# Experimental GpSimd accumulating DMA of a `w_down` slice: new destination tile and new set-up before the transfer

A Trainium2 kernel in raw Bass, reviewed for correctness before it was run.

## The reference

~~~python
import math
import jax, jax.numpy as jnp
from jax import lax
import numpy as np
D_MODEL = 2048
BATCH = 1
SEQ = 256
DEPTH = 1
CHUNK = 64
EPS = 1e-6
GMLP_BLOCK = 128
GMLP_WIDTH = D_MODEL // 2
GMLP_GROUPS = 8
GMLP_GROUP_DIM = GMLP_WIDTH // GMLP_GROUPS
HEAD_DIM = 64
N_Q_HEADS = 16
N_KV_HEADS = 4
GQA_GROUP = N_Q_HEADS // N_KV_HEADS
WINDOW = 128
WINDOW_CHUNKS = WINDOW // CHUNK
Q_WIDTH = N_Q_HEADS * HEAD_DIM
KV_WIDTH = N_KV_HEADS * HEAD_DIM
N_BUCKETS = 32
MAX_DISTANCE = 128
D_FF = 4 * D_MODEL
CONV_WIDTH = 3
OFF_U = 0
OFF_V = OFF_U + GMLP_WIDTH
OFF_Q = OFF_V + GMLP_WIDTH
OFF_K = OFF_Q + Q_WIDTH
OFF_KV = OFF_K + KV_WIDTH
OFF_GA = OFF_KV + KV_WIDTH
OFF_GB = OFF_GA + D_MODEL
IN_COLS = OFF_GB + D_MODEL
kernel_name = "hybrid_gmlp_swa_sink_block"
def rms_norm(x, g):
    xf = x.astype(jnp.float32)
    y = xf * lax.rsqrt(jnp.mean(xf * xf, axis=-1, keepdims=True) + EPS)
    return (y * g.astype(jnp.float32)).astype(x.dtype)
def layer_norm(x, g, b):
    xf = x.astype(jnp.float32)
    mu = jnp.mean(xf, axis=-1, keepdims=True)
    var = jnp.mean(jnp.square(xf - mu), axis=-1, keepdims=True)
    y = (xf - mu) * lax.rsqrt(var + EPS)
    return (y * g.astype(jnp.float32) + b.astype(jnp.float32)).astype(x.dtype)
def t5_bucket(rel):
    nb = N_BUCKETS // 2
    ret = (rel > 0).astype(jnp.int32) * nb
    n = jnp.abs(rel)
    max_exact = nb // 2
    nf = jnp.maximum(n, 1).astype(jnp.float32)
    large = max_exact + (jnp.log(nf / max_exact) / math.log(MAX_DISTANCE / max_exact)
                         * (nb - max_exact)).astype(jnp.int32)
    large = jnp.minimum(large, nb - 1)
    return ret + jnp.where(n < max_exact, n, large)
def gmlp_branch(u, v, ln_v_g, ln_v_b, w_spatial, b_spatial):
    b, s, _ = v.shape
    v = layer_norm(v, ln_v_g, ln_v_b)
    vb = v.reshape(b, s // GMLP_BLOCK, GMLP_BLOCK, GMLP_GROUPS, GMLP_GROUP_DIM)
    pos = jnp.arange(GMLP_BLOCK)
    mask = (pos[None, :] // CHUNK) <= (pos[:, None] // CHUNK)
    ws = jnp.where(mask[None], w_spatial, jnp.zeros((), w_spatial.dtype))
    sp = jnp.einsum('gij,bnjgc->bnigc', ws, vb) + b_spatial.T[None, None, :, :, None]
    return u * sp.reshape(b, s, GMLP_WIDTH)
def swa_branch(q, k, v, rel_bias, sinks):
    b, s, _ = q.shape
    nc = s // CHUNK
    kw = WINDOW_CHUNKS * CHUNK
    qc = q.reshape(b, nc, CHUNK, N_KV_HEADS, GQA_GROUP, HEAD_DIM)
    pad = (WINDOW_CHUNKS - 1) * CHUNK
    def band(t):
        tp = jnp.pad(t, ((0, 0), (pad, 0), (0, 0)))
        tp = tp.reshape(b, nc + WINDOW_CHUNKS - 1, CHUNK, N_KV_HEADS, HEAD_DIM)
        parts = [tp[:, w:w + nc] for w in range(WINDOW_CHUNKS)]
        return jnp.concatenate(parts, axis=2)
    kb, vb = band(k), band(v)
    scores = jnp.einsum('bcqhgd,bckhd->bchgqk', qc, kb).astype(jnp.float32) / math.sqrt(HEAD_DIM)
    qi = jnp.arange(CHUNK)[:, None]
    kj = jnp.arange(kw)[None, :]
    rel = kj - pad - qi
    bias = rel_bias.astype(jnp.float32)[t5_bucket(rel)]
    bias = jnp.transpose(bias, (2, 0, 1)).reshape(N_KV_HEADS, GQA_GROUP, CHUNK, kw)
    scores = scores + bias[None, None]
    key_pos = jnp.arange(nc)[:, None] * CHUNK + jnp.arange(kw)[None, :] - pad
    valid = (key_pos >= 0)[None, :, None, None, None, :]
    scores = jnp.where(valid, scores, jnp.float32(-1e30))
    sink = sinks.astype(jnp.float32).reshape(N_KV_HEADS, GQA_GROUP)[None, None, :, :, None, None]
    m = jnp.maximum(jnp.max(scores, axis=-1, keepdims=True), sink)
    p = jnp.exp(scores - m)
    probs = p / (jnp.sum(p, axis=-1, keepdims=True) + jnp.exp(sink - m))
    out = jnp.einsum('bchgqk,bckhd->bcqhgd', probs.astype(v.dtype), vb)
    return out.reshape(b, s, Q_WIDTH)
def conv_ffn(h, w_up, conv_w, w_down):
    s = h.shape[1]
    up = h @ w_up
    upp = jnp.pad(up, ((0, 0), (CONV_WIDTH - 1, 0), (0, 0)))
    conv = sum(upp[:, i:i + s] * conv_w[i] for i in range(CONV_WIDTH))
    gate, val = conv[..., :D_FF], conv[..., D_FF:]
    return (jax.nn.gelu(gate, approximate=True) * val) @ w_down
def setup_inputs(seed: int = 0) -> dict:
    key = jax.random.key(seed)
    ks = jax.random.split(key, 20)
    f32 = jnp.float32
    nrm = lambda k, shp, sc: jax.random.normal(k, shp, f32) * sc
    return {
        "x": nrm(ks[0], (BATCH, SEQ, D_MODEL), 1.0),
        "ln_pre_mix": 1.0 + nrm(ks[1], (D_MODEL,), 0.05),
        "w_in": nrm(ks[2], (D_MODEL, IN_COLS), D_MODEL ** -0.5),
        "ln_v_g": 1.0 + nrm(ks[3], (GMLP_WIDTH,), 0.05),
        "ln_v_b": nrm(ks[4], (GMLP_WIDTH,), 0.02),
        "w_spatial": nrm(ks[5], (GMLP_GROUPS, GMLP_BLOCK, GMLP_BLOCK), GMLP_BLOCK ** -0.5),
        "b_spatial": 1.0 + nrm(ks[6], (GMLP_GROUPS, GMLP_BLOCK), 0.1),
        "rel_bias": nrm(ks[7], (N_BUCKETS, N_Q_HEADS), 0.2),
        "sinks": nrm(ks[8], (N_Q_HEADS,), 0.5),
        "w_a_out": nrm(ks[9], (GMLP_WIDTH, D_MODEL), GMLP_WIDTH ** -0.5),
        "w_b_out": nrm(ks[10], (Q_WIDTH, D_MODEL), Q_WIDTH ** -0.5),
        "w_o": nrm(ks[11], (D_MODEL, D_MODEL), D_MODEL ** -0.5),
        "ln_post_mix": 1.0 + nrm(ks[12], (D_MODEL,), 0.05),
        "ln_pre_ffn": 1.0 + nrm(ks[13], (D_MODEL,), 0.05),
        "w_up": nrm(ks[14], (D_MODEL, 2 * D_FF), D_MODEL ** -0.5),
        "conv_w": nrm(ks[15], (CONV_WIDTH, 2 * D_FF), CONV_WIDTH ** -0.5),
        "w_down": nrm(ks[16], (D_FF, D_MODEL), D_FF ** -0.5),
        "ln_post_ffn": 1.0 + nrm(ks[17], (D_MODEL,), 0.05),
    }
def reference(x, ln_pre_mix, w_in, ln_v_g, ln_v_b, w_spatial, b_spatial, rel_bias, sinks,
              w_a_out, w_b_out, w_o, ln_post_mix, ln_pre_ffn, w_up, conv_w, w_down,
              ln_post_ffn):
    for _ in range(DEPTH):
        h = rms_norm(x, ln_pre_mix)
        proj = h @ w_in
        z = jax.nn.gelu(proj[..., OFF_U:OFF_Q], approximate=True)
        u, v_sg = z[..., :GMLP_WIDTH], z[..., GMLP_WIDTH:]
        q = proj[..., OFF_Q:OFF_K]
        k = proj[..., OFF_K:OFF_KV]
        v = proj[..., OFF_KV:OFF_GA]
        gate_a = jax.nn.sigmoid(proj[..., OFF_GA:OFF_GB])
        gate_b = jax.nn.sigmoid(proj[..., OFF_GB:])
        y_a = gmlp_branch(u, v_sg, ln_v_g, ln_v_b, w_spatial, b_spatial) @ w_a_out
        y_b = swa_branch(q, k, v, rel_bias, sinks) @ w_b_out
        mix = (gate_a * y_a + gate_b * y_b) @ w_o
        x = x + rms_norm(mix, ln_post_mix)
        h2 = rms_norm(x, ln_pre_ffn)
        x = x + rms_norm(conv_ffn(h2, w_up, conv_w, w_down), ln_post_ffn)
    return x
_drawn_inputs = setup_inputs
def setup_inputs(seed=0):
    import zlib
    import numpy as np
    out = dict(_drawn_inputs(seed))
    spreads = {}
    factors = {'ln_v_b': 5.617, 'sinks': 8.0}
    for name, (base, spread) in spreads.items():
        noise = np.random.default_rng([zlib.crc32(name.encode()), seed]).standard_normal(out[name].shape)
        drawn = base * np.exp(spread * noise) if base else spread * noise
        out[name] = __import__('jax').numpy.asarray(drawn.astype(out[name].dtype))
    for name, factor in factors.items():
        out[name] = (out[name] * factor).astype(out[name].dtype)
    return out
~~~

## The kernel before

This version passed the check below.

Parts that the change does not touch are left out, as marked.

~~~python
import math
from contextlib import ExitStack
import concourse.bass as bass
from concourse import mybir
ALU = mybir.AluOpType
ACT = mybir.ActivationFunctionType
AX = mybir.AxisListType
F32 = mybir.dt.float32
F32R = mybir.dt.float32r
P = 128
S = 256
T = S // P
D = 2048
KD = D // P
GW = 1024
G8 = GW // P
CHUNK = 64
HD = 64
HQ = 16
HKV = 4
REP = HQ // HKV
QW = HQ * HD
KVW = HKV * HD
BUCKETS = 32
FF = 4 * D
EPS = 1e-6
OFF_V = GW
OFF_Q = 2 * GW
OFF_GA = OFF_Q + QW + 2 * KVW
REL = 192
UNIT = 2048
HALF = UNIT // 2
RAW = 4
RING = 4
GC = 256
SW = 1024
N_VSG = 0
N_QKV = N_VSG + KD
N_U = N_QKV + 2 * 2 * (QW + 2 * KVW) // GC
N_GATE = N_U + 2 * 2 * GW // GC
N_Y = N_GATE + 2 * 2 * 2 * D // GC
N_WO = N_Y + 2 * 2 * D // GC
N_UP = N_WO + 2 * KD
N_DOWN = N_UP + 2 * 2 * 2 * FF // GC
N_END = N_DOWN + 2 * FF // P
G_QKV = 0
G_U = G_QKV + (QW + 2 * KVW) // GC
G_GATE = G_U + GW // GC
G_Y = G_GATE + 2 * D // GC
G_UP = G_Y + 2 * D // GC
G_END = G_UP + 2 * FF // GC
XPIECES = ((0, 1), (1, 2), (2, 3), (3, 4), (4, 8), (8, 16))
def block_program(nc, x, x_t, pre_gains, w_in, ln_v_g, ln_v_b, w_spatial, b_spatial, rel_bias, sinks, w_a_out, w_b_out,
                  w_o, ln_post_mix, w_up, conv_w, w_down, ln_post_ffn, bucket_onehot, out):
    x = x.rearrange("b s d -> (b s) d")
    out = out.rearrange("b s d -> (b s) d")
    bias_rows = nc.dram_tensor("bias_rows", (CHUNK, HQ * REL), F32, kind="Internal").ap()
    def by_ktile(w):
        return w.rearrange("(k p) c -> p k c", p=P)
    w_in, w_a_out, w_b_out, w_o, w_up, w_down = (by_ktile(w) for w in (w_in, w_a_out, w_b_out, w_o, w_up, w_down))
    with ExitStack() as ctx:
        def sb(name, shape, dt=F32):
            return ctx.enter_context(nc.sbuf_tensor(name, shape, dt))
        def sem(name):
            return ctx.enter_context(nc.semaphore(name))
# ... lines 66 to 101 left out
        pT = region(22656, REP, P)
        q_st = region(23168, 2, P)
        k_st = region(23424, P + CHUNK)
        v_st = region(23616, 2, HD)
# ... lines 106 to 133 left out
        s_hi, s_lo = forms[:, 7168:7680], forms[:, 7680:8192]
        a_parts = sb("a_parts", [P, 2, 3 * P], F32R)
        a_hi, a_lo = a_parts[:, 0, :], a_parts[:, 1, :]
        s123 = convw[:].rearrange("p i t -> p (i t)")
        s4 = rrow[:, 0:P]
# ... lines 139 to 142 left out
        EARLY = 2
        early_hi = [part_of_actT(8 + 4 * h) for h in range(EARLY)]
        early_lo = [part_of_actT(10 + 4 * h) for h in range(EARLY)]
        ps = ctx.enter_context(nc.psum_tensor("ps", [P, 8, 512], F32))
# ... lines 147 to 163 left out
        copied = sem("copied")
        summed = sem("summed")
        scaled = sem("scaled")
        pool_done = sem("pool_done")
        ident_ready = sem("ident_ready")
        warm_set = sem("warm_set")
        idle_set = sem("idle_set")
        rb_perm = sem("rb_perm")
        bias_mm = sem("bias_mm")
        bias_out = sem("bias_out")
        sq_done = sem("sq_done")
        tot_done = sem("tot_done")
        ms_done = sem("ms_done")
        rt_done = sem("rt_done")
        rs_done = sem("rs_done")
        tr_done = sem("tr_done")
        hi_split = sem("hi_split")
        lo_split = sem("lo_split")
        sink_ready = sem("sink_ready")
        k_dup = sem("k_dup")
        v_tr = sem("v_tr")
        v_cp = sem("v_cp")
        z_gelu = sem("z_gelu")
        z_step = sem("z_step")
        u_gelu = sem("u_gelu")
        staged = sem("staged")
        scored = sem("scored")
        spatial = sem("spatial")
        att = sem("att")
        exped = sem("exped")
        p_tr = sem("p_tr")
        p_cp = sem("p_cp")
        pv_mm = sem("pv_mm")
        pv_out = sem("pv_out")
        sp_step = sem("sp_step")
        br_hi = sem("br_hi")
        br_lo = sem("br_lo")
        sig_done = sem("sig_done")
        y_step = sem("y_step")
        tile0_done = sem("tile0_done")
        column0_done = sem("column0_done")
        sw_out = sem("sw_out")
        x1_done = sem("x1_done")
        rrep_done = sem("rrep_done")
        rrow_tr = sem("rrow_tr")
        rrow_done = sem("rrow_done")
        normed = sem("normed")
        halo = sem("halo")
        conv_step = sem("conv_step")
        gelu_done = sem("gelu_done")
        ff_done = sem("ff_done")
        form_summed = sem("form_summed")
        form_hi = sem("form_hi")
        form_lo = sem("form_lo")
        test_sem = sem("test_sem")
        test_dma = sem("test_dma")
        v_staged = sem("v_staged")
        u_copied = sem("u_copied")
        u_summed = sem("u_summed")
        u_rounded = sem("u_rounded")
        u_rest = sem("u_rest")
        c_summed = sem("c_summed")
        fin = sem("fin")
        MIX_IN, LNV, MIX_OUT, FFN_IN, FFN_OUT = 0, 2, 4, 6, 8
        SWEEP_MIX, SWEEP_FFN = 10, 14
        ZSUM, ZNEG = 18, 20
        LAST_SQ, LAST_SUM = (22, 23), (24, 25)
        WARM, WARM_OUT = 28, 29
        ROOT, RECIP = 32, 64
        MAX, TOP, SHIFT, SINKEXP, SUM, DEN, RDEN = range(7)
        ATT = (10, 9)
        SHIFTED = (6, 5)
        XC = 512
        WARM_PASSES = 9
        SUMS, HALVES_HI = 7, 7
        FREED = (-5, -4, -3, -2)
        GROUPS = ((FF // P // 2 - RAW) // 3, (FF // P // 2 - 2 * RAW) // 3)
        LEFT = (RAW + 3 * GROUPS[0]) * 2 - (FF // P - 8)
        class Group:
            def __init__(self, sweep, g):
                unit = RAW + 3 * g
                self.k = 2 * unit
                self.before = N_DOWN + FF // P * sweep + 2 * unit
                self.freed = self.before - (3 if g == 0 else 5)
                self.slots = [(unit + x) % RAW for x in range(3)]
                self.landed = [16 * ((self.before // 2 + x) // RAW + 1) for x in range(3)]
                self.forms = GROUPS[0] * sweep + g
                self.first = g == 0
        CONV = 6
        YS = 3
        def head_at(i):
            return i // REP * REP + i % 2 * 2 + i % REP // 2
        def att_base(kv, n):
            return kv * sum(ATT) + n * ATT[0]
        block = ctx.enter_context(nc.Block())
        @block.sync
        def _(sp):
            def load(m, slot, src):
                if not (isinstance(m, int) and m == 0):
                    sp.wait_ge(lo_ready, 8 * m + (2 * slot - 6))
                dst = raw[:, slot, :].rearrange("p (k c) -> p k c", k=src.shape[1])
                sp.dma_start(dst, src).then_inc(raw_landed[slot], 16)
            def load_x(i):
                k0, k1 = XPIECES[i]
                sp.dma_start(xT[:, k0:k1, :], x_t[:, k0:k1, :]).then_inc(x_landed[i], 16)
            def units_a(m, w, c0, c1):
                for s in range(RAW):
                    load(m, s, w[:, s % 2 * 8:s % 2 * 8 + 8, bass.ds((c0, c1)[s // 2], GC)])
            def units_b(m, w, i, c0):
                for s in range(RAW):
                    load(m, s, w[:, bass.ds(8 * i + 2 * s, 2), c0:c0 + SW])
            load_x(0)
            for c in range(2):
                sp.dma_start(raw[:, 0, c * 512:(c + 1) * 512], w_in[:, 0, OFF_V + c * 512:OFF_V + (c + 1) * 512])\
                  .then_inc(first_half_landed[c], 16)
            load_x(1)
            for c, landed in enumerate((second_half_landed, raw_landed[0])):
                sp.dma_start(raw[:, 0, HALF + c * 512:HALF + (c + 1) * 512],
                             w_in[:, 1, OFF_V + c * 512:OFF_V + (c + 1) * 512]).then_inc(landed, 16)
            for k, landed in ((2, third_half_landed), (3, raw_landed[1])):
                load_x(k)
                sp.dma_start(raw[:, 1, k % 2 * HALF:(k % 2 + 1) * HALF], w_in[:, k, OFF_V:OFF_V + SW]).then_inc(landed, 16)
            load_x(4)
            for s in (2, 3):
                load(0, s, w_in[:, 2 * s:2 * s + 2, OFF_V:OFF_V + SW])
            load_x(5)
            for s in range(RAW):
                load(1, s, w_in[:, 8 + 2 * s:10 + 2 * s, OFF_V:OFF_V + SW])
                if s == 1:
                    sp.dma_start(xn, x.rearrange("(t p) d -> p t d", p=P)).then_inc(x_rows_landed, 16)
            sp.dma_start(relb[:], rel_bias).then_inc(small["relb"], 16)
            sp.dma_start(onehot[:], bucket_onehot).then_inc(small["onehot"], 16)
            sp.dma_start(sink_nat[:], sinks.partition_broadcast(P)).then_inc(small["sink"], 16)
            sp.dma_start(wsT, w_spatial).then_inc(small["ws"], 16)
            sp.dma_start(convw[:], conv_w).then_inc(small["convw"], 16)
            sp.dma_start(lnvg, ln_v_g.partition_broadcast(P)).then_inc(small["lnvg"], 16)
            sp.dma_start(lnvb, ln_v_b.partition_broadcast(P)).then_inc(small["lnvb"], 16)
            sp.dma_start(bsp, b_spatial.partition_broadcast(P)).then_inc(small["bsp"], 16)
            for base, turns, off in ((N_QKV // 8, (QW + 2 * KVW) // (2 * GC), OFF_Q),
                                     (N_U // 8, GW // (2 * GC), 0), (N_GATE // 8, 2 * D // (2 * GC), OFF_GA)):
                with sp.Fori(0, turns) as i:
                    units_a(i + base, w_in, i * (2 * GC) + off, i * (2 * GC) + (off + GC))
            with sp.Fori(0, D // (2 * GC)) as i:
                for s in range(RAW):
                    load(i + N_Y // 8, s, (w_a_out, w_b_out)[s % 2][:, :, bass.ds(i * (2 * GC) + s // 2 * GC, GC)])
            for sweep in range(2):
                for i in range(KD // 8):
                    units_b(N_WO // 8 + sweep * (KD // 8) + i, w_o, i, sweep * SW)
            for s in range(RAW):
                sp.wait_ge(lo_ready, N_UP + 2 * s - 6)
                both = w_up[:, 4 * s:4 * s + 4, :].rearrange("p k (g c) -> p g k c", g=2)[:, :, :, 0:GC]
                sp.dma_start(raw[:, s, :].rearrange("p (g k c) -> p g k c", g=2, k=4), both).then_inc(raw_landed[s], 16)
            with sp.Fori(1, FF // GC) as i:
                units_a(i + N_UP // 8, w_up, i * GC, i * GC + FF)
            for sweep in range(2):
                with sp.Fori(0, FF // P // 8) as i:
                    units_b(i + (N_DOWN // 8 + sweep * (FF // P // 8)), w_down, i, sweep * SW)
            pieces = [(0, 0, SW), (0, SW, D)] + [(1, c, c + SW // 2) for c in range(0, D, SW // 2)]
            for i, (t, c0, c1) in enumerate(pieces):
                sp.wait_ge(fin, i + 1)
                sp.dma_start(out[t * P:(t + 1) * P, c0:c1], x1[:, t, c0:c1]).then_inc(out_stored, 16)
            sp.wait_ge(out_stored, 16 * len(pieces))
        @block.gpsimd
        def _(pool):
            pool.memset(stat[:, WARM:WARM + 1], 1.0).then_inc(warm_set, 1)
            pool.memset(ident[:], 0.0).then_inc(pool_done, 1)
            pool.wait_ge(pool_done, 1)
            pool.affine_select(out=ident[:], in_=ident[:], compare_op=ALU.not_equal, fill=1.0, base=0,
                               pattern=[[-1, P]], channel_multiplier=1).then_inc(ident_ready, 1)
            pool.memset(kT[:, :, 0:CHUNK], 0.0).then_inc(pool_done, 1)
            pool.memset(vT[:, :, 0:CHUNK], 0.0).then_inc(pool_done, 1)
            pool.memset(mask0, 0.0).then_inc(pool_done, 1)
            pool.wait_ge(pool_done, 4)
            pool.memset(mask0[0:CHUNK, 0:CHUNK], -1e30).then_inc(pool_done, 1)
            pool.wait_ge(small["ws"], 16)
            pool.memset(q_st, 0.0).then_inc(test_sem, 1)
            pool.wait_ge(test_sem, 1)
            pool.dma_start(q_st, w_down[:, 0:1, 0:256].rearrange("p k (a b) -> p (k a) b", a=2), accum_op=ALU.add).then_inc(test_dma, 16)
            pool.wait_ge(test_dma, 16)
            pool.memset(wsT[CHUNK:P, :, 0:CHUNK], 0.0).then_inc(pool_done, 1)
        @block.scalar
        def _(act):
            def split(m, h, fresh=False, free=None):
                if fresh and h == 2:
                    act.wait_ge(third_half_landed, 16)
                else:
                    act.wait_ge(raw_landed[h // 2], 16 * m + 16)
                if not fresh:
                    act.wait_ge(half_used, 8 * m + (h - RING + 1 if free is None else free))
                act.activation(w_hi[:, h % RING, :], raw[:, h // 2, h % 2 * HALF:(h % 2 + 1) * HALF], ACT.Copy)\
                   .then_inc(hi_ready, 1)
            def split_xs(m, h, src, free=None):
                act.wait_ge(half_used, 8 * m + (h - RING + 1 if free is None else free))
                act.activation(xs[:, h % RING, 0, :], src, ACT.Copy)
                split(m, h, free=free)
            def copy_out(g, bank, used):
                act.wait_ge(half_used, used)
                if not (isinstance(g, int) and g == 0):
                    act.wait_ge(summed, g)
                act.activation(lo_part, ps[:, bank:bank + 2, S:2 * S], ACT.Copy).then_inc(copied, 1)
            def split_x(k):
                for i, (k0, k1) in enumerate(XPIECES):
                    if k0 == k:
                        act.wait_ge(x_landed[i], 16)
                act.activation(actT[:, k, 0, :], xT[:, k, :], ACT.Copy, scale=gvec[:, 0, k:k + 1]).then_inc(hi_split, 1)
            def split_rows(which, before, quarter):
                for k in range(4 * quarter, 4 * quarter + 4):
                    act.wait_ge(tr_done, before + k + 1)
                    act.activation(actT[:, k, 0, :], ps[:, 4 + k % 4, 0:S], ACT.Copy, scale=gvec[:, which, k:k + 1])\
                       .then_inc(hi_split, 1)
            def split_early(m, h):
                act.wait_ge(raw_landed[h // 2], 16 * m + 16)
                act.activation(early_hi[h], raw[:, h // 2, h % 2 * HALF:(h % 2 + 1) * HALF], ACT.Copy).then_inc(hi_ready, 1)
            def split_first_rows(which, before, t):
                tokens = slice(t * P, (t + 1) * P)
                for k in range(4):
                    act.wait_ge(tr_done, before + 4 * t + k + 1)
                    act.activation(actT[:, k, 0, tokens], ps[:, 4 + k, tokens], ACT.Copy, scale=gvec[:, which, k:k + 1])\
                       .then_inc(hi_split, 1)
            def square(src, junk, col, done_sem=None):
                act.activation(junk, src, ACT.Square, accum_out=stat[:, col:col + 1]).then_inc(sq_done, 1)
            def root(col, t, before):
                act.wait_ge(ms_done, before + t + 1)
                act.activation(stat[:, ROOT + col + t:ROOT + col + t + 1], stat[:, col + t:col + t + 1], ACT.Sqrt)\
                   .then_inc(rt_done, 1)
            def load_root_table(i):
                act.activation(stat[:, WARM_OUT + i:WARM_OUT + i + 1], stat[:, WARM:WARM + 1], ACT.Sqrt)
            act.dma_start(gvec[:], pre_gains).then_inc(small["gains"], 16)
            act.wait_ge(warm_set, 1)
            load_root_table(0)
            for c, ready in enumerate((first_columns_ready, hi_ready)):
                act.wait_ge(first_half_landed[c], 16)
                act.activation(w_hi[:, 0, c * 512:(c + 1) * 512], raw[:, 0, c * 512:(c + 1) * 512], ACT.Copy).then_inc(ready, 1)
            for c, (landed, ready) in enumerate(((second_half_landed, first_columns_ready), (raw_landed[0], hi_ready))):
                act.wait_ge(landed, 16)
                act.activation(w_hi[:, 1, c * 512:(c + 1) * 512], raw[:, 0, HALF + c * 512:HALF + (c + 1) * 512], ACT.Copy)\
                   .then_inc(ready, 1)
            act.wait_ge(small["gains"], 16)
            for h in (2, 3):
                split_x(h)
                split(0, h, fresh=True)
            for h, k in ((4, 4), (5, None), (6, 6), (7, None)):
                if k is not None:
                    split_x(k)
                    split_x(k + 1)
                split(0, h)
            for h, k in ((0, 8), (1, 10), (2, 12), (3, 14), (4, None), (5, None), (6, None), (7, None)):
                if k is not None:
                    split_x(k)
                    split_x(k + 1)
                split(1, h)
                if h in (3, 4):
                    act.wait_ge(x_rows_landed, 16)
                    if h == 4:
                        act.wait_ge(sq_done, 1)
                    square(xn[:, h - 3, :], xs[:].rearrange("p r a s -> p (r a s)"), MIX_IN + h - 3)
                if h == 5:
                    for t in range(T):
                        root(MIX_IN, t, 0)
            for i in range((N_U - N_QKV) // 8):
                m = i + N_QKV // 8
                for h in range(8):
                    split(m, h)
                    if i == 0 and h == 3:
                        for t in range(T):
                            act.wait_ge(rs_done, t + 1)
                            act.wait_ge(half_used, N_QKV)
                            act.activation(zv[:, t, :], ps[:, 4 + 2 * t:6 + 2 * t, :], ACT.Gelu_apprx_tanh,
                                           scale=stat[:, RECIP + MIX_IN + t:RECIP + MIX_IN + t + 1],
                                           accum_out=stat[:, ZSUM + t:ZSUM + t + 1]).then_inc(z_gelu, 1)
                    if i > 0 and h == 3:
                        copy_out(2 * i - 1, 2, 8 * m)
                    if h == 7:
                        copy_out(2 * i, 0, 8 * m + 4)
                    if i == 1 and h in (0, 1):
                        t = h
                        act.wait_ge(z_step, t + 1)
                        act.activation(xs[:, 2 * t:2 * t + 2, :, :], zv[:, t, :], ACT.Square,
                                       bias=stat[:, ZNEG + t:ZNEG + t + 1],
                                       accum_out=stat[:, LNV + t:LNV + t + 1]).then_inc(sq_done, 1)
                    if i == 1 and h == 5:
                        for t in range(T):
                            root(LNV, t, T)
                if i == 1:
                    act.wait_ge(bias_out, 1)
                    act.dma_start(bias_rows.rearrange("q (h r) -> h q r", h=HQ),
                                  biasrow[0:HQ].unsqueeze(1).broadcast_to([HQ, CHUNK, REL])).then_inc(bias_stored, 16)
                if i == 2:
                    act.wait_ge(bias_stored, 16)
                    skewed = bass.AP(tensor=bias_rows.tensor, offset=CHUNK - 1,
                                     ap=[[HQ * REL - 1, CHUNK], [REL, HQ], [1, 2 * CHUNK]])
                    for half in range(2):
                        act.dma_start(bias[half * CHUNK:(half + 1) * CHUNK], skewed).then_inc(bias_landed[half], 16)
            m = N_U // 8
            for h in range(8):
                split(m, h)
                if h == 3:
                    copy_out(G_U - 1, 2, N_U)
                if h == 7:
                    copy_out(G_U, 0, N_U + 4)
            act.wait_ge(scaled, G_U - 1)
            act.wait_ge(pool_done, 4)
            for kv in range(HKV):
                for half in range(2):
                    ins = act.activation(kT[half * HD:(half + 1) * HD, kv, CHUNK:],
                                         ksum[kv % 2 * HD:kv % 2 * HD + HD, kv // 2, :], ACT.Copy)
            ins.then_inc(k_dup, 1)
            act.wait_ge(small["sink"], 16)
            act.activation(sink[:].rearrange("p (k a b) -> p k a b", a=2, b=2),
                           sink_nat[:].rearrange("p (k b a) -> p k a b", a=2, b=2), ACT.Copy).then_inc(sink_ready, 1)
            for h in range(8):
                split(m + 1, h)
                if h == 3:
                    copy_out(G_U + 1, 2, N_U + 8)
                if h == 7:
                    copy_out(G_U + 2, 0, N_U + 12)
            def gate_turn(kv, n, first=False):
                j = 2 * kv + n
                m = j + N_GATE // 8
                for h in range(3):
                    split(m, h)
                if first:
                    act.wait_ge(v_cp, 2)
                    act.wait_ge(z_step, 4 * T)
                    act.wait_ge(pool_done, 6)
                else:
                    act.wait_ge(scored, j)
                act.activation(q_st, qT[:, bass.ds(2 * kv, 2), n * P:(n + 1) * P], ACT.Copy)
                act.activation(k_st, kT[:, kv, n * P:n * P + P + CHUNK], ACT.Copy)
                act.activation(z_st, zv[:, :, bass.ds(j * P, P)], ACT.Copy)
                act.activation(w_st, wsT[:, j, :], ACT.Copy).then_inc(staged, 1)
                split(m, 3)
                copy_out(2 * j + (G_GATE - 1), 2, 8 * m)
                if first:
                    act.wait_ge(scaled, G_GATE)
                    act.activation(uT, uT, ACT.Gelu_apprx_tanh).then_inc(u_gelu, 1)
                split(m, 4)
                split(m, 5)
                act.wait_ge(att, att_base(kv, n) + SHIFTED[n])
                act.activation(sc, sc, ACT.Exp).then_inc(exped, 1)
                act.activation(soft[:, SINKEXP, :], soft[:, SHIFT, :], ACT.Exp).then_inc(exped, 1)
                if not first:
                    act.wait_ge(pv_mm, j)
                act.activation(v_st, vband[:, 2 * n:2 * n + 2, bass.ds(kv * HD, HD)], ACT.Copy).then_inc(v_staged, 1)
                split(m, 6)
                split(m, 7)
                copy_out(2 * j + G_GATE, 0, 8 * m + 4)
                act.wait_ge(p_tr, j + 1)
                act.activation(pT, ps[:, 5, :].rearrange("p (g q) -> p g q", g=REP), ACT.Copy).then_inc(p_cp, 1)
            gate_turn(0, 0, first=True)
            gate_turn(0, 1)
            with act.Fori(1, HKV) as kv:
                for n in range(2):
# ... lines 517 to 704 left out
        def _(dve):
# ... lines 706 to 713 left out
            def add_out(g, bank, dst):
                dve.wait_ge(copied, g + 1)
                dve.tensor_tensor(dst, ps[:, bank:bank + 2, 0:S], lo_part, ALU.add).then_inc(summed, 1)
            def add_scaled(g, bank, dst):
                add_out(g, bank, dst)
                dve.wait_ge(summed, g + 1)
                dve.tensor_tensor(dst, dst, rrow[:].unsqueeze(1).broadcast_to([P, 2, S]), ALU.mult).then_inc(scaled, 1)
            def mean_square(col, width, t, sem, count):
                dve.wait_ge(sem, count)
                c = stat[:, col + t:col + t + 1]
                dve.tensor_scalar(c, c, 1.0 / width, EPS, ALU.mult, ALU.add).then_inc(ms_done, 1)
            def recip(col, t, before):
                dve.wait_ge(rt_done, before + t + 1)
# ... lines 727 to 754 left out
            def total(col, sweep_col, t, sq_before):
                dve.wait_ge(sq_done, sq_before + T + t + 1)
                dve.tensor_tensor(stat[:, col + t:col + t + 1], stat[:, sweep_col + t:sweep_col + t + 1],
                                  stat[:, sweep_col + T + t:sweep_col + T + t + 1], ALU.add).then_inc(tot_done, 1)
            dve.memset(rrow[:], 0.0).then_inc(idle_set, 1)
            dve.wait_ge(small["gains"], 16)
# ... lines 761 to 795 left out
            for i in range((N_U - N_QKV) // 8):
                m = i + N_QKV // 8
                for h in range(8):
# ... lines 799 to 811 left out
                    if i == 1 and h == 6:
                        for t in range(T):
                            recip(LNV, t, T)
                            dve.tensor_scalar(zv[:, t, :], zv[:, t, :], stat[:, ZNEG + t:ZNEG + t + 1],
                                              stat[:, RECIP + LNV + t:RECIP + LNV + t + 1], ALU.add,
                                              ALU.mult).then_inc(z_step, 1)
                    if i > 0 and h == 3:
# ... lines 819 to 836 left out
            for h in range(8):
# ... lines 838 to 845 left out
                if h == 5:
                    dve.wait_ge(small["lnvb"], 16)
                    for t in range(T):
                        dve.wait_ge(z_step, 2 * T + t + 1)
                        dve.tensor_tensor(zv[:, t, :], zv[:, t, :], lnvb, ALU.add).then_inc(z_step, 1)
                if h == 7:
                    add_scaled(G_U + 2, 0, uT[:, 4:6, :])
# ... lines 853 to 856 left out
            def gate_turn(kv, n, first=False):
# ... lines 858 to 874 left out
                dve.scalar_tensor_tensor(out=sc.rearrange("q (a b) k -> q a b k", a=2), in0=ps[:, 4:6, 0:2 * P].rearrange("q a (b k) -> q a b k", b=2),
                                         scalar=HD ** -0.5, in1=bias[:, heads, :].rearrange("q (a b) k -> q a b k", a=2),
                                         op0=ALU.mult, op1=ALU.add).then_inc(att, 1)
                at = at + 1
                if not first:
                    pv_copy(kv if n else kv - 1, 1 - n)
                if n == 0:
                    dve.wait_ge(att, at)
                    dve.tensor_tensor(sc, sc, mask0.unsqueeze(1).broadcast_to([P, REP, P]), ALU.add).then_inc(att, 1)
                    at = at + 1
                dve.wait_ge(att, at)
# ... lines 886 to 893 left out
                dve.wait_ge(exped, 2 * j + 2)
                dve.tensor_reduce(soft[:, SUM, :], sc, AX.X, ALU.add).then_inc(att, 1)
                dve.wait_ge(att, at + 5)
                dve.tensor_tensor(soft[:, DEN, :], soft[:, SUM, :], soft[:, SINKEXP, :], ALU.add).then_inc(att, 1)
                dve.wait_ge(att, at + 6)
                dve.reciprocal(soft[:, RDEN, :], soft[:, DEN, :]).then_inc(att, 1)
# ... lines 900 to 908 left out
                dve.tensor_tensor(spat, ps[:, 7, 0:S].rearrange("c (t i) -> c t i", t=T),
                                  bsp[:, j, :].unsqueeze(1).broadcast_to([P, T, P]), ALU.add).then_inc(sp_step, 1)
                dve.wait_ge(sp_step, 2 * j + 1)
                dve.tensor_tensor(uT[:, j, :].rearrange("c (t i) -> c t i", t=T),
# ... lines 913 to 918 left out
            def branch(g, bank, c, which, is_out=False):
# ... lines 920 to 925 left out
                else:
# ... lines 927 to 930 left out
                    dve.wait_ge(y_step, done + 2)
                    dve.tensor_tensor(gates[:, bass.ds(2 * c, 2), :], ysum, yprod, ALU.add).then_inc(y_step, 1)
            def y_turn(i, first=False):
                m = i + N_Y // 8
# ... lines 935 to 985 left out
            def residual(piece, t, parts=1):
# ... lines 987 to 992 left out
                for c0 in range(piece * XC, (piece + 1) * XC, width):
                    part = x1[:, t, c0:c0 + width]
                    dve.scalar_tensor_tensor(out=part, in0=part,
                                             scalar=stat[:, RECIP + MIX_OUT + t:RECIP + MIX_OUT + t + 1],
                                             in1=x2[:, t, c0:c0 + width], op0=ALU.mult, op1=ALU.add).then_inc(x1_done, 1)
            def last_out(c, dst, gains, ready, count):
                cols = slice(c * (SW // 2), (c + 1) * (SW // 2))
                dve.wait_ge(ready, count)
                dve.tensor_tensor(dst[:, cols], ps[:, 2 + c, :], gains[:, cols], ALU.mult).then_inc(sw_out, 1)
            def first_columns_mean(sweep_col, i, sq_count, tot_count):
                dve.wait_ge(sq_done, sq_count)
                part = stat[:, LAST_SUM[i]:LAST_SUM[i] + 1]
                dve.tensor_tensor(part, stat[:, sweep_col + 1:sweep_col + 2], stat[:, sweep_col + T + 1:sweep_col + T + 2],
                                  ALU.add).then_inc(tot_done, 1)
                dve.wait_ge(tot_done, tot_count)
                dve.tensor_scalar(part, part, 1.0 / D, EPS, ALU.mult, ALU.add).then_inc(tot_done, 1)
            def last_mean(col, i, sq_count, tot_count):
                dve.wait_ge(sq_done, sq_count)
                dve.wait_ge(tot_done, tot_count)
                dve.scalar_tensor_tensor(out=stat[:, col + 1:col + 2], in0=stat[:, LAST_SQ[i]:LAST_SQ[i] + 1],
                                         scalar=1.0 / D, in1=stat[:, LAST_SUM[i]:LAST_SUM[i] + 1], op0=ALU.mult,
                                         op1=ALU.add).then_inc(ms_done, 1)
            for h in range(EARLY):
                split_early(m, h)
# ... lines 1017 to 1052 left out
            def conv(g, local, it, src, dst, tile0):
# ... lines 1054 to 1062 left out
                for i in (1, 0):
                    for a in range(2):
                        dve.wait_ge(conv_step, done + (2 * (1 - i) + a + 1))
                        dve.scalar_tensor_tensor(out=dst[:, a, :], in0=src[:, a, i:i + S], scalar=w(i, a),
                                                 in1=dst[:, a, :], op0=ALU.mult, op1=ALU.add).then_inc(conv_step, 1)
            def gate_half(it, first=False):
                g = 2 * it + G_UP
# ... lines 1070 to 1107 left out
            def sum_forms(sweep, gr):
# ... lines 1109 to 1117 left out
                dve.wait_ge(raw_landed[gr.slots[2]], gr.landed[2])
                dve.tensor_tensor(s1, a21, a22, ALU.add).then_inc(form_summed, 1)
                dve.tensor_tensor(t13, quarters[:, :, 1, :], quarters[:, 0, :, :], ALU.subtract).then_inc(form_summed, 1)
                dve.wait_ge(form_summed, n + 1)
# ... lines 1122 to 1165 left out
            def sum_products(sweep):
                u = yn[sweep]
                p5, p6, p7 = (ps[:, 4 * sweep + q, :] for q in (1, 2, 3))
                dve.wait_ge(u_copied, sweep + 1)
                dve.tensor_tensor(u[:, 0, BLK:SW], p6, u[:, 0, 0:BLK], ALU.add).then_inc(u_summed, 1)
                dve.wait_ge(u_summed, 4 * sweep + 1)
                dve.tensor_tensor(u[:, 1, 0:BLK], p7, u[:, 0, BLK:SW], ALU.add).then_inc(u_summed, 1)
                dve.tensor_tensor(u[:, 0, BLK:SW], p5, u[:, 0, BLK:SW], ALU.add).then_inc(u_summed, 1)
                dve.wait_ge(u_summed, 4 * sweep + 2)
                dve.tensor_tensor(u[:, 1, BLK:SW], p5, u[:, 1, 0:BLK], ALU.add).then_inc(u_summed, 1)
            def rest_of_u():
                for t in range(T):
# ... lines 1178 to 1180 left out
            def down_turn(sweep, i, first=False, last=False):
                m = i + (N_DOWN // 8 + sweep * (FF // P // 8))
                for h in range(LEFT if last and sweep == 0 else 0, 8):
# ... lines 1184 to 1189 left out
                    if first and sweep == 1 and h == 3:
                        dve.wait_ge(half_used, N_DOWN + FF // P)
                        dve.wait_ge(u_summed, 4)
                        for t in range(T):
                            dve.tensor_tensor(two(yn[0][:, t, :]), ps[:, 4 + 2 * t:6 + 2 * t, :], two(yn[0][:, t, :]),
                                              ALU.add).then_inc(c_summed, 1)
                    if first and sweep == 1 and h == 5:
                        dve.wait_ge(small["gain2"], 16)
# ... lines 1198 to 1212 left out
            def result(t, sweep, outs, c0=0, c1=SW):
                dve.wait_ge(sw_out, outs)
                part = x1[:, t, sweep * SW + c0:sweep * SW + c1]
                dve.scalar_tensor_tensor(out=part, in0=yn[sweep][:, t, c0:c1],
                                         scalar=stat[:, RECIP + FFN_OUT + t:RECIP + FFN_OUT + t + 1], in1=part,
                                         op0=ALU.mult, op1=ALU.add).then_inc(fin, 1)
            total(FFN_OUT, SWEEP_FFN, 0, 5 * T + 1)
            mean_square(FFN_OUT, D, 0, tot_done, 4)
# ... lines 1221 to 1234 left out
        def _(pe):
# ... lines 1236 to 1414 left out
            def gate_turn(kv, n, first=False, last=False):
                j = 2 * kv + n
                def scores():
# ... lines 1418 to 1425 left out
                    for g in range(REP):
                        d = slice(g % 2 * HD, g % 2 * HD + HD)
                        for par in range(2):
                            ins = pe.matmul(ps[par * CHUNK:(par + 1) * CHUNK, 4 + g % 2, g // 2 * P:g // 2 * P + P],
                                            q_st[d, g // 2, par * CHUNK:(par + 1) * CHUNK],
                                            k_st[d, par * CHUNK:par * CHUNK + 2 * CHUNK], start=True, stop=True)
                    ins.then_inc(scored, 1)
# ... lines 1433 to 1544 left out
_INS = ["x", "x_t", "pre_gains", "w_in", "ln_v_g", "ln_v_b", "w_spatial", "b_spatial", "rel_bias", "sinks", "w_a_out",
        "w_b_out", "w_o", "ln_post_mix", "w_up", "conv_w", "w_down", "ln_post_ffn"]
_OUTS = [((1, S, D), "float32")]
def bucket_onehot():
# ... lines 1549 to 1556 left out
def kernel(**inputs):
# ... lines 1558 to 1568 left out
    for name in _INS + ["bucket_onehot"]:
        a = bucket_onehot() if name == "bucket_onehot" else _np.ascontiguousarray(laid[name])
        arrays[f"in_{name}_dram"] = a
        args.append(nc.dram_tensor(f"in_{name}_dram", a.shape, _mybir.dt.from_np(a.dtype), kind="ExternalInput").ap())
    for i, (shape, dtype) in enumerate(_OUTS):
        dt = _mybir.dt.from_np(_np.dtype(dtype))
        args.append(nc.dram_tensor(f"out_{i}_dram", shape, dt, kind="ExternalOutput").ap())
# ... lines 1576 to 1580 left out
~~~

## The change

The pool engine already tries out an accumulating DMA of a small slice of `w_down` while the rest of the kernel runs. This version aims that transfer at the float32r tile `a_parts`, so that one DMA would add a weight slice and deliver it in the rounded form the matmuls take. The staging tile `q_st` and the extra set-up semaphore step are no longer needed. The completion wait stays in front of the last `wsT` memset, so the rest of the schedule is unchanged.

~~~diff
--- before.py
+++ after.py
@@ -335,11 +335,9 @@
             pool.memset(mask0, 0.0).then_inc(pool_done, 1)
             pool.wait_ge(pool_done, 4)
             pool.memset(mask0[0:CHUNK, 0:CHUNK], -1e30).then_inc(pool_done, 1)
             pool.wait_ge(small["ws"], 16)
-            pool.memset(q_st, 0.0).then_inc(test_sem, 1)
-            pool.wait_ge(test_sem, 1)
-            pool.dma_start(q_st, w_down[:, 0:1, 0:256].rearrange("p k (a b) -> p (k a) b", a=2), accum_op=ALU.add).then_inc(test_dma, 16)
+            pool.dma_start(a_parts[:, 0, 0:256], w_down[:, 0:1, 0:256].rearrange("p k c -> p (k c)"), accum_op=ALU.add).then_inc(test_dma, 16)
             pool.wait_ge(test_dma, 16)
             pool.memset(wsT[CHUNK:P, :, 0:CHUNK], 0.0).then_inc(pool_done, 1)
         @block.scalar
         def _(act):
~~~

## The check

The check is the build for the chip, then a run in the instruction-level simulator with its race detector on. The run must end, and the outputs must be finite and agree with the reference within bounds. The ways it can end:

A. it passes
B. a data race: two accesses to the same memory (SBUF, PSUM or DRAM) that nothing orders, a PSUM bank conflict among them
C. a semaphore race: a wait that different increments can meet, or an increment or clear that is not ordered with a wait and can change what the wait sees
D. deadlock or hang: instructions wait on each other for ever, whether the build finds the cycle, the simulator stops, or the run times out
E. NaN or inf turns up in an output or on the way
F. wrong values: finite, but they differ from the reference by more than the check allows
G. a read of memory that was never written or still holds another tile's data, or an access out of bounds
H. the build refuses the kernel: no space, an operand or instruction that the hardware rules do not allow, or a check of the builder such as low-precision accumulation
I. the chip stops the program with an error

## The review, before the run

**Dtypes of the new transfer (least trusted).** The old destination `q_st` comes from `region(...)`, and its accumulating DMA was accepted. The new one is `a_parts = sb("a_parts", [P, 2, 3 * P], F32R)`, while `w_down` is declared with `_mybir.dt.from_np(a.dtype)`, which should be float32.

The Trainium skill's DMA page says that a float32r destination always counts as a cast. It lists cast and accumulate as two separate features, each tied to GpSimd. `pool.dma_start(..., accum_op=ALU.add)` is on the right engine for each. The line now needs both in one transfer, and nothing in the code shows that combination being accepted. A builder rule against accumulating with differing dtypes, or into float32r, would stop it before simulation.

**Initial contents of the destination.** An accumulating DMA reads its destination. The old code ran `pool.memset(q_st, 0.0)` and waited on `test_sem`. Both are gone, and no replacement writes `a_parts[:, 0, 0:256]`.

The only visible uses of the tile are the views `a_hi` and `a_lo`. With `form_hi` and `form_lo` they appear to belong to the late FFN sums. When pool gets past `small["ws"]`, the 256 columns have therefore very likely never been written. The simulator holds NaN there, so unless a check stops the read, NaN + w = NaN is stored in all 128 × 256 elements. If the build accepts the line, a check on unwritten reads or on NaN would stop at this DMA.

If no such check covers a DMA's destination read, the NaN should be harmless. The later hi split should overwrite `a_hi` before any matmul reads it, though those lines are not shown.

**Ordering against later users of `a_parts`.** Pool waits `test_dma` ≥ 16, the full increment of one DMA, and only then issues `pool.memset(wsT[CHUNK:P, :, 0:CHUNK], 0.0)`. That memset is the sixth `pool_done` increment: ident, kT, vT, mask0, the -1e30 corner, wsT. ACT waits `pool_done` ≥ 6 in `gate_turn(0, 0, first=True)`. Its `staged` and later `exped` increments carry the order on to PE and DVE. Writers of the forms in the FFN phase come after that, so no race is visible.

**Semaphores.** `test_dma` gets one increment of 16 and has one wait. `test_sem` now has neither an increment nor a wait, so it cannot block. `pool_done` counts are unchanged: the waits at 1, 4 and 6 still match.

**`q_st`.** ACT fully writes it with `act.activation(q_st, qT[...], ACT.Copy)` on every `gate_turn` before `staged`. Removing the pool writes takes away an early writer and exposes no unwritten read.

**Shapes and bounds.** `w_down[:, 0:1, 0:256]` is [128, 1, 256], and `p k c -> p (k c)` gives [128, 256]. The destination slice is [128, 256] inside a 384-column row. The merged `k` has size one, as in the old rearrange that built. Partitions come from dim 0 on both sides, and the innermost runs are 1 KiB contiguous.

**Source.** `w_down` is an input that nothing writes, so concurrent sync loads of it are only reads.

**Aliasing.** `a_parts` is its own `sb` allocation, not a slice of a region. Lines 139–142 are hidden, so a second view with an early user cannot be fully excluded, but none is shown.

**PSUM and hang.** No PSUM access, loop or cross-engine wait changes. Pool does one memset and one wait less.

**Values.** The output changes only if columns of `a_hi` survive to a matmul. The three-block width and the form names suggest a full rewrite first.

The open points are the builder's treatment of accumulate into float32r, and the accumulate onto unwritten bytes. The first is judged earlier.

Chances: A 0.19, B 0.03, C 0.01, D 0.01, E 0.16, F 0.02, G 0.20, H 0.36, I 0.02.

Forecast: H

## The result

The version read memory that it had not written, or went out of bounds.

~~~text
RuntimeError: Attempt to read data for sbuf tensor a_parts (id: 22) accessed memory that's uninitialized
~~~

## Why

The fault is in the one changed statement and in what was removed with it. The new line is `pool.dma_start(a_parts[:, 0, 0:256], ..., accum_op=ALU.add)`. An accumulating DMA does not only write its destination. It reads the old bytes, adds the source, and writes the sum back. The Trainium skill's DMA page says that the accumulate reads its destination and writes it later.

The version before gave that read something to find. `pool.memset(q_st, 0.0).then_inc(test_sem, 1)` filled the whole destination, and `pool.wait_ge(test_sem, 1)` held the DMA until the memset was done. The change moved the destination to `a_parts` and deleted both lines. No write of `a_parts` took their place.

The order of events on the pool queue is as follows. Pool sets up `ident`, `kT`, `vT` and `mask0`, waits on `small["ws"]` for 16, and issues the DMA. None of those instructions touches `a_parts`. The tile is its own allocation, `sb("a_parts", [P, 2, 3 * P], F32R)`, and its visible views are `a_hi` and `a_lo`. No printed line writes it before the DMA.

The DMA therefore reads 128 × 256 elements that hold nothing. The simulator refuses the read: "Attempt to read data for sbuf tensor a_parts (id: 22) accessed memory that's uninitialized".

The message names the tensor, not the instruction. The rest follows from the diff. The version before passed, and its other accesses to `a_parts` are unchanged. The only new access to the tile is this DMA, and its source is `w_down`. The read of `a_parts` can only be the accumulate's read of its destination.

Several things have no part in this. The slice is in bounds: 256 of 384 columns, on 128 partitions. The wait on `test_dma` for 16 matches the single DMA. `test_sem` is left without an increment or a wait, so it blocks nothing. Removing the memset of `q_st` does no harm by itself, since in the printed code ACT fills that tile in each `gate_turn` before it signals `staged`. Accumulating into float32r was not what stopped the program, because it got as far as a data read.

No repair is shown. The smallest one is to restore the removed pattern on the new destination, with the memset through a float32 view of it (not run):

`pool.memset(a_parts[:, 0, 0:256].bitcast(F32), 0.0).then_inc(test_sem, 1)`
`pool.wait_ge(test_sem, 1)`

These go in front of the DMA. If the build accepts that memset, this would remove the unwritten read, because the sum would then start from a defined zero. The wait is needed as well as the memset, because the DMA must not read before the memset has landed.

Dropping `accum_op` is another way (not run). A plain transfer does not use the old contents, but it would no longer try the accumulate.

The evidence does not settle whether that memset on a float32r tile is accepted, or what the accumulate into float32r would then compute. So it does not show that the repaired version would pass.

## On a chip

On a chip the same DMA would add the slice to whatever bytes were left in SBUF, because an accumulate reads its destination; `a_parts[:, 0, 0:256]` would then hold values that depend on those bytes. Whether that reaches the output depends on whether the later writers of `a_hi` rewrite those columns before they are read, which no printed line settles.

## The review in hindsight

The review named the cause and chose another letter. Under "Initial contents of the destination" it says that the memset is gone, that no replacement writes `a_parts[:, 0, 0:256]`, and that the columns "have therefore very likely never been written". That is the fault, yet G got 0.20.

The remarks "The first is judged earlier" and "nothing in the code shows that combination being accepted" are both true; what went wrong is the weight put on them. A builder refusal of accumulate into float32r was given 0.36, but no rule against it was at hand. The DMA page places both cast and accumulate on GpSimd and states no ban on having both. An order of stages counts only if the earlier stage really objects.

The review also divided the chance of a stop at this read between E (0.16) and G (0.20), by following NaN through the sum. The code gave a firmer hint: the passing version filled the destination and waited before the same kind of DMA. With that pair removed, no printed line writes the new destination before the DMA reads it, while the dtype rule was a possibility with no text behind it.

## What to carry to other kernels

Treat the destination of an accumulating DMA as an input. When such a DMA gets a new destination, look for the instruction that wrote those bytes first and for the wait that orders the two. If a change deletes a memset and its semaphore wait, check whether the next instruction still reads the memory, even where it looks like a pure write. When choosing between faults, put one that the lines establish ahead of a tool rule for which no text is at hand.
